# A change to a kernel

A Trainium2 kernel in raw Bass. Each change is traced through the code before it is run; then its result is given, and at the end why.

## The inputs

From the reference program:

~~~python
D_MODEL = 1024
BATCH = 1
SEQ = 256
DEPTH = 1
CHUNK = 64
Q_BLOCK = 128
DSA_HEADS = 8
DSA_HEAD_DIM = D_MODEL // DSA_HEADS
IDX_HEADS = 8
IDX_DIM = 64
IDX_TOPK_MAX = 256
GLA_HEADS = 4
GLA_DK = D_MODEL // 2 // GLA_HEADS
GLA_DV = D_MODEL // GLA_HEADS
GATE_RANK = 16
GATE_TAU = 16.0
N_EXPERTS = 32
TOP_K = 4
D_FF = D_MODEL
SWIGLU_LIMIT = 7.0
SWIGLU_ALPHA = 1.702
EXPERT_BLOCK = 128
EPS = 1e-6
IN_SIZES = (DSA_HEADS * DSA_HEAD_DIM, DSA_HEADS * DSA_HEAD_DIM, DSA_HEADS * DSA_HEAD_DIM,
            IDX_HEADS * IDX_DIM, IDX_DIM, IDX_HEADS,
            GLA_HEADS * GLA_DK, GLA_HEADS * GLA_DK, GLA_HEADS * GLA_DV, GLA_HEADS * GLA_DV,
            GATE_RANK, D_MODEL, D_MODEL)
IN_WIDTH = sum(IN_SIZES)
kernel_name = 'hybrid_dsa_gla_moe_adaln_block'
_drawn_inputs = setup_inputs
def setup_inputs(seed: int = 0) -> dict:
    key = jax.random.key(seed)
    ks = jax.random.split(key, 24)
    D = D_MODEL
    def nrm(k, shape, scale):
        return jax.random.normal(k, shape, jnp.float32) * scale
    return {
        'x': nrm(ks[0], (BATCH, SEQ, D), 1.0),
        'c': nrm(ks[1], (BATCH, D), 1.0),
        'w_ada': nrm(ks[2], (DEPTH, D, 6 * D), D ** -0.5),
        'b_ada': nrm(ks[3], (DEPTH, 6 * D), 0.02),
        'norm1_g': 1.0 + nrm(ks[4], (DEPTH, D), 0.02),
        'w_in': nrm(ks[5], (DEPTH, D, IN_WIDTH), D ** -0.5),
        'w_gate_lr': nrm(ks[6], (DEPTH, GATE_RANK, GLA_HEADS * GLA_DK), GATE_RANK ** -0.5),
        'b_gate': nrm(ks[7], (DEPTH, GLA_HEADS * GLA_DK), 0.1),
        'gla_norm_g': 1.0 + nrm(ks[8], (DEPTH, GLA_DV), 0.02),
        'w_branch_a': nrm(ks[9], (DEPTH, DSA_HEADS * DSA_HEAD_DIM, D), (DSA_HEADS * DSA_HEAD_DIM) ** -0.5),
        'w_branch_b': nrm(ks[10], (DEPTH, GLA_HEADS * GLA_DV, D), (GLA_HEADS * GLA_DV) ** -0.5),
        'w_out': nrm(ks[11], (DEPTH, D, D), D ** -0.5),
        'norm2_g': 1.0 + nrm(ks[12], (DEPTH, D), 0.02),
        'router_w': nrm(ks[13], (DEPTH, D, N_EXPERTS), D ** -0.5),
        'router_b': nrm(ks[14], (DEPTH, N_EXPERTS), 0.01),
        'w_gate_up': nrm(ks[15], (DEPTH, N_EXPERTS, D, 2 * D_FF), D ** -0.5),
        'b_gate_up': nrm(ks[16], (DEPTH, N_EXPERTS, 2 * D_FF), 0.02),
        'w_down': nrm(ks[17], (DEPTH, N_EXPERTS, D_FF, D), D_FF ** -0.5),
        'b_down': nrm(ks[18], (DEPTH, N_EXPERTS, D), 0.02),
        'final_g': 1.0 + nrm(ks[19], (D,), 0.02),
    }
def setup_inputs(seed=0):
    import zlib
    import numpy as np
    out = dict(_drawn_inputs(seed))
    spreads = {}
    factors = {'gla_norm_g': 3.889,
     'b_gate_up': 6.732,
     'b_down': 8.0,
     'final_g': 7.897,
     'router_b': 3.764}
    for name, (base, spread) in spreads.items():
        noise = np.random.default_rng([zlib.crc32(name.encode()), seed]).standard_normal(out[name].shape)
        drawn = base * np.exp(spread * noise) if base else spread * noise
        out[name] = __import__('jax').numpy.asarray(drawn.astype(out[name].dtype))
    for name, factor in factors.items():
        out[name] = (out[name] * factor).astype(out[name].dtype)
    return out
~~~

## The kernel

This version passes the check below. Parts that the changes do not touch are left out, as marked.

~~~python
import itertools
import math
from contextlib import ExitStack
import concourse.bass as bass
from concourse import mybir
F32 = mybir.dt.float32
I32 = mybir.dt.int32
BF16 = mybir.dt.bfloat16
ALU = mybir.AluOpType
ACT = mybir.ActivationFunctionType
AX = mybir.AxisListType
ds = bass.ds
P = 128
CHUNK = 64
# ... lines 15 to 17 left out
TOP_K = 4
LIMIT = 7.0
ALPHA = 1.702
GATE_MOST = LIMIT / (1.0 + math.exp(-ALPHA * LIMIT))
HIDDEN = -1.0e30
GONE = -3.0e38
PAD = -2.0e38
SLOTS = 64
PLAN = (
# ... lines 27 to 35 left out
    + [("ya0", "A"), ("ya1", "A"), ("lg4", "V"), ("lg5", "V"), ("gb2", "V"), ("gb3", "V")]
    + [(f"pt{i}", "A") for i in range(2, 6)] + [(f"o{i}", "V") for i in range(4)] + [("ya2", "A"), ("ya3", "A")]
    + [("ga0", "A"), ("ga1", "A"), ("ga2", "A"), ("ga3", "A"), ("ab0", "V")]
    + [(f"yT{i}", "A") for i in range(4)] + [("gm0", "A"), ("gm1", "A"), ("ab1", "V")]
# ... lines 40 to 46 stand in the diff
FIRST = ["ada0", "ada1", "ada2", "colA", "xT0", "xT2", "ada3", "colB", "xT1", "xT3"]
TAKEN = [(name, TAKER[name]) for name in FIRST] + PLAN[10:]
OUT_COUNT = {name: 1 + sum(1 for _, w in TAKEN[:n] if w == who) for n, (name, who) in enumerate(TAKEN)}
# ... lines 50 to 59 left out
def hybrid_block(nc, x, c, w_ada, b_ada, norm1_g, w_in, w_gate_lr, b_gate, gla_norm_g, w_branch_a, w_branch_b, w_out,
                 norm2_g, router_w, router_b, w_gate_up, b_gate_up, w_down, b_down, final_g, out):
    _, T, D = x.shape
    TT, KT = T // P, D // P
# ... lines 64 to 69 left out
    E = w_gate_up.shape[1]
    MAXB = E + T * TOP_K // SLOTS
# ... lines 72 to 84 left out
    with ExitStack() as ctx:
        KB = 1024
        base = 16512
        def sb(name, at_kb, shape, dt=F32):
            return nc.alloc_sbuf_tensor_at(name, shape, dt, offset=base + int(at_kb * KB))
        def sem(name):
            return ctx.enter_context(nc.semaphore(name))
# ... lines 92 to 102 left out
        S = [None, sb("S1", 72, [P, GH * DV]), sb("S2", 84, [P, GH * DV]), sb("S3", 92, [P, GH * DV])]
# ... lines 104 to 145 left out
        ident = sb("ident", 194, [P, P])
        ones = sb("ones", 194.5, [P, P])
        inv32 = sb("inv32", 195, [P, P])
        stack = sb("stack", 197.0, [P, 32])
        before = sb("before", 195.5, [P, P])
# ... lines 151 to 155 left out
        def small(name, shape, dt=F32):
            n = 1
            for s in shape[1:]:
                n *= s
            t = sb(name, m_at[0], shape, dt)
            m_at[0] += (n * 4 + 31) // 32 * 32 / KB
            assert base + m_at[0] * KB <= 229368
            return t
# ... lines 164 to 181 left out
        rt_a = small("rt_a", [P, 8])
        rt_b = small("rt_b", [P, 8])
        lg = sb("lg", 184, [P, TT, E + TOP_K])
# ... lines 185 to 217 stand in the diff
        gt2q = sb("gt2q", 149.75, [P, 512])
        pick = sb("pick", 151.75, [P, TT, SLOTS], BF16)
        part = [sb(f"part{i}", at, [P, TT, D], BF16) for i, at in enumerate((120, 124, 190))]
# ... lines 221 to 223 left out
        xg = sb("xg", 128, [P, 4, P])
        gx = sb("gx", 130, [P, 512])
        gcl = sb("gcl", 132, [P, 512])
        sig = sb("sig", 134, [P, 512])
        act_t = sb("act_t", 138, [P, 512])
        actT = sb("actT", 140, [P, 4, P])
        ysb = sb("ysb", 142, [P, 512])
        sel = sb("sel", 144, [P, TT, SLOTS])
        selw = sb("selw", 144.5, [P, TT, 2, SLOTS])
        selwT = sb("selwT", 145.5, [P, T])
        wT = sb("wT", 147, [P, P])
        esel = sb("esel", 148, [3 * E, SLOTS], BF16)
# ... lines 236 to 239 left out
        bank = [ctx.enter_context(nc.psum_tensor(f"bank{i}", [P, 512], F32)) for i in range(8)]
        sum_bank = [[bank[6], bank[7]], [bank[0], bank[1]]]
        gu_bank = [bank[4], bank[3]]
        x_bank, a_bank = bank[2], bank[5]
        tile_full = sem("tile_full")
        out_act = sem("out_act")
        out_dve = sem("out_dve")
        piece_in = [sem(f"piece_in{i}") for i in range(NP2)]
        x_in, wsm_in, wgl_in, late_in = (sem(n) for n in ("x_in", "wsm_in", "wgl_in", "late_in"))
        param_in, param_full, param_out = (sem(n) for n in ("param_in", "param_full", "param_out"))
        g2_in, fg_in, brow_in = sem("g2_in"), sem("fg_in"), sem("brow_in")
        modq_ready = sem("modq_ready")
        pool_step, dve_step, act_step = sem("pool_step"), sem("dve_step"), sem("act_step")
        consts_ready = sem("consts_ready")
        gain1_ready = sem("gain1_ready")
        csig_ready, silc_ready, xss_ready, xvar_ready, xroot_ready, xn_ready = (
            sem(n) for n in ("csig_ready", "silc_ready", "xss_ready", "xvar_ready", "xroot_ready", "xn_ready"))
        softp_ready, gsum_ready, gexp_ready, gdiff_ready, gdec_ready, kd_ready = (
            sem(n) for n in ("softp_ready", "gsum_ready", "gexp_ready", "gdiff_ready", "gdec_ready", "kd_ready"))
        rel_used, at_masked, s_ready = sem("rel_used"), sem("at_masked"), sem("s_ready")
        nmx_ready, exp_ready, prob_ready, gsig_ready = sem("nmx_ready"), sem("exp_ready"), sem("prob_ready"), sem("gsig_ready")
# ... lines 261 to 267 stand in the diff
        x2_kept, x2_back = sem("x2_kept"), sem("x2_back")
        gu_in = [sem(f"gu_in{j}") for j in range(8)]
        dn_in = [sem(f"dn_in{j}") for j in range(4)]
        bgu_in, bd_in = sem("bgu_in"), sem("bd_in")
        gu_used = [sem(f"gu_used{j}") for j in range(8)]
        dn_used = [sem(f"dn_used{j}") for j in range(3)]
        bias3_ready = sem("bias3_ready")
        part_ready, left_ready, gate_ready, esel_ready, scaled_act, scaled_dve = (sem(n) for n in ("part_ready", "left_ready", "gate_ready", "esel_ready", "scaled_act", "scaled_dve"))
        sel_ready, gath_full, gx_out, gxT_full, xg_out = (
            sem(n) for n in ("sel_ready", "gath_full", "gx_out", "gxT_full", "xg_out"))
        selw_ready, selwT_full, selw_out = sem("selw_ready"), sem("selwT_full"), sem("selw_out")
        gu_full, gcl_ready, ucl_ready, sig_ready, gs_ready, act_ready = (
            sem(n) for n in ("gu_full", "gcl_ready", "ucl_ready", "sig_ready", "gs_ready", "act_ready"))
        actT_full, actT_out, y_full, y_out, sc_full = (
            sem(n) for n in ("actT_full", "actT_out", "y_full", "y_out", "sc_full"))
        numbers_ready, zrow_ready = sem("numbers_ready"), sem("zrow_ready")
        iota_ready, add_done, last_full = sem("iota_ready"), sem("add_done"), sem("last_full")
        fss_ready, fvar_ready, froot_ready, rs_ready, stored = (
            sem(n) for n in ("fss_ready", "fvar_ready", "froot_ready", "rs_ready", "stored"))
        def tile(name):
            return bank[NUMBER[name] % 8]
        def wait_tile(eng, name):
            eng.wait_ge(tile_full, NUMBER[name] + 1)
# ... lines 291 to 295 left out
        def wait_out(eng, name):
            eng.wait_ge(out_act if TAKER[name] == "A" else out_dve, OUT_COUNT[name])
        class Steps:
# ... lines 299 to 305 left out
            def settle(self):
                self.eng.wait_ge(*self.last)
        block = ctx.enter_context(nc.Block())
        @block.sync
        def _(sp):
            def load_expert_piece(e, j):
                if j < 8:
                    w = w_gate_up[0, e, (j // 2) * 2 * P:(j // 2 + 1) * 2 * P, :].rearrange("(p r) n -> p r n", r=2)
                    sp.dma_start(gu_slot[j][:], w[:, j % 2, :]).then_inc(gu_in[j], 16)
                else:
                    i = j - 8
                    w = w_down[0, e, (i // 2) * 4 * P:(i // 2 + 1) * 4 * P, :].rearrange("(p r) n -> p r n", r=4)
                    sp.dma_start(dn_slot[i][:], w[:, 2 * (i % 2):2 * (i % 2) + 2, :]).then_inc(dn_in[i], 16)
            def land(e, n):
                w, rows, r = ((w_gate_up, slice(n * 2 * P, (n + 1) * 2 * P), 2) if n < 4 else
                              (w_down, slice((n - 4) * 4 * P, (n - 3) * 4 * P), 4))
                src = w[0, e, rows, :] if isinstance(e, int) else w[0, ds(e, 1), rows, :].rearrange("a p n -> (a p) n")
                sp.dma_start(landing[n % 3][:].rearrange("p a n -> p (a n)"),
                             src.rearrange("(p r) n -> p (r n)", r=r)).then_inc(unit_landed[n], 16)
            for n, (kind, i, last) in enumerate(PIECES):
                if n >= NP2:
                    wait_read(sp, PIECES[n - NP2][2])
                sp.dma_start(piece[n % NP2][:], piece_source(kind, i)).then_inc(piece_in[n % NP2], 16)
                if n == 3:
                    sp.dma_start(wsm[:, :, 0:96], columns(w_in, col["ki"], 96)).then_inc(wsm_in, 16)
                    sp.dma_start(wsm[:, :, 96:P], columns(w_in, col["lr"], 32)).then_inc(wsm_in, 16)
                if n == 4:
                    sp.dma_start(wgl[:], w_gate_lr[0]).then_inc(wgl_in, 16)
                if n == 7:
                    sp.dma_start(gng[:], gla_norm_g[0:1, :].to_broadcast([P, DV])).then_inc(late_in, 16)
                    sp.dma_start(wr[:], router_w[0].rearrange("(k p) n -> p k n", p=P)).then_inc(late_in, 16)
                    sp.dma_start(rb[:], router_b[0:1, :]).then_inc(late_in, 16)
                if kind in ("wa", "wb"):
                    wait_tile(sp, "o3")
                    load_expert_piece(0, 8 + 2 * (kind == "wb") + i)
            for j in range(8):
                user = [last for n, (_, _, last) in enumerate(PIECES) if n % NP2 == j // 2][-1]
                wait_read(sp, user)
                load_expert_piece(0, j)
            second_unit_in_place = [gu_in[1], gu_in[3], gu_in[5], gu_in[7], dn_in[1], dn_in[3]]
            for t in range(TT):
                sp.wait_ge(x2_ready, 2 * t + 2)
                sp.dma_start(x2_store[t * P:(t + 1) * P, :], xs[:, t, :]).then_inc(x2_kept, 16)
            sp.wait_ge(h2_ready, 4)
            sp.wait_ge(gate_ready, 3)
            land(1, 0)
            sp.wait_ge(x2_kept, 32)
            sp.wait_ge(gath_full, 1)
            sp.wait_ge(part_ready, 3 * TT)
# ... lines 355 to 369 stand in the diff
            sp.wait_ge(second_unit_in_place[4], 16 * E)
            sp.dma_start(xs[:], x2_store.rearrange("(t p) n -> p t n", p=P)).then_inc(x2_back, 16)
            for t in range(TT):
                for q in range(2):
                    cols_ = slice(512 * q, 512 * q + 512)
                    sp.wait_ge(scaled_dve if t else scaled_act, q + 1)
                    sp.dma_start(out[0, t * P:(t + 1) * P, cols_], final[:, t, cols_]).then_inc(stored, 16)
            sp.wait_ge(stored, 32 * TT)
        @block.gpsimd
        def _(pool):
# ... lines 380 to 405 left out
            pool.dma_start(sc2g[:], norm2_g[0:1, :].to_broadcast([P, D])).then_inc(g2_in, 16)
            for part, dst in ((2, gt1), (3, sh2), (5, gt2), (4, fgb)):
                pool.dma_start(dst[:], b_ada[0:1, part * D:(part + 1) * D].to_broadcast([P, D])).then_inc(brow_in, 16)
# ... lines 409 to 414 left out
            step(nc.gpsimd.iota(steps8[:], [[SLOTS, T // SLOTS]], base=0, channel_multiplier=0,
                                allow_small_or_imprecise_dtypes=True))
            step.settle()
            step(nc.gpsimd.memset(steps8[:, 0:1], -1.0))
            for i in range(3):
# ... lines 420 to 426 stand in the diff
            for q in range(2):
                step.settle()
                step(nc.gpsimd.tensor_copy(gt2q[64 * q:64 * q + 64, :], gt2[64 * q:64 * q + 64, 512 * q:512 * q + 512]), gate_ready)
            pool.wait_ge(bd_in, 64)
            step.settle()
            step(nc.gpsimd.tensor_tensor(bd[:], bd[:], gt2[:], ALU.mult), gate_ready)
            pool.wait_ge(tables_ready, 1)
            with pool.Fori(1, E) as e:
                free = pool.value_load(table_used[0:1, ds(e, 1)], min_val=1, max_val=MAXB + 1)
                for j in range(12):
                    place, there, used = ((gu_slot[j][:], gu_in[j], gu_used[j]) if j < 8 else
# ... lines 438 to 440 left out
                    nc.gpsimd.tensor_copy(place, landing[j // 2 % 3][:, j % 2, :]).then_inc(there, 16)
        @block.scalar
        def _(act):
# ... lines 444 to 450 left out
            def take(name, *ops):
                wait_tile(act, name)
                for n, (o, i, f, kw) in enumerate(ops):
                    ins = A(o, i, f, **kw)
                    if n == len(ops) - 1:
                        step(ins, out_act)
                    else:
                        step(ins)
# ... lines 459 to 472 left out
            take("small", (kiT[0:64, :], tile("small")[0:64, 0:T], ACT.Copy, {}),
                 (kiT[64:P, :], tile("small")[0:64, 0:T], ACT.Copy, {}),
                 (wiT[:], tile("small")[64:64 + IH, 0:T], ACT.Copy, dict(scale=float(IH) ** -0.5)),
                 (lrT[:], tile("small")[96:96 + RANK, 0:T], ACT.Copy, {}))
# ... lines 477 to 555 left out
            for i in range(4):
                wait_tile(act, f"o{i}")
                for j in range(2):
                    step(A(ojunk[:], tile(f"o{i}")[:, j * DV:(j + 1) * DV], ACT.Square,
                           accum_out=sq[:, 2 * i + j:2 * i + j + 1]), oss_ready)
# ... lines 561 to 604 left out
            step(A(warm[:, 1:2], ident[:, 0:1], ACT.Exp))
            for t in range(TT):
                act.wait_ge(rneg_ready, t + 1)
                step(A(eexp[:, t, :], lg[:, t, 0:E], ACT.Exp, bias=nr8[:, t:t + 1]), rexp_ready)
            act.wait_ge(gath_full, 1)
# ... lines 610 to 638 stand in the diff
                    act.wait_ge(add_done, 2 * t + q + 1)
                    step.settle()
                    step(A(junk2[:, 0:512], xs[:, t, 512 * q:512 * q + 512], ACT.Square, accum_out=sq[:, 2 * q + t:2 * q + t + 1]),
# ... lines 642 to 649 left out
        def _(dve):
            V = nc.vector
            step = Steps(dve, dve_step)
            def chain(ins, signal=None):
                step(ins, signal)
                step.settle()
            def inverse_root(n, count, seen, var_ready, root_ready, first=0, done=None):
# ... lines 657 to 659 left out
                dve.wait_ge(root_ready, 1 if n > 1 else first + 1)
# ... lines 661 to 714 left out
            for t in range(TT):
                first = 2 * t * CHUNK + CHUNK
# ... lines 717 to 894 left out
            second_norm(1)
            for n, s_ in enumerate(gu_used + dn_used + [y_full]):
                step(V.memset(primer[:, n:n + 1], 0.0), s_)
# ... lines 898 to 903 stand in the diff
                chain(V.tensor_copy(lg[:, t, 0:E], tile(f"rl{t}")[:, 0:E]), out_dve)
                chain(V.max(r8[:, t, :], lg[:, t, 0:E]))
# ... lines 906 to 976 stand in the diff
                dve.wait_ge(selw_ready, g1_)
# ... lines 978 to 994 stand in the diff
                dve.wait_ge(last_full, t + 1)
                for q in range(2):
                    cols_ = slice(512 * q, 512 * q + 512)
                    step(V.tensor_tensor(xs[:, t, cols_], sum_bank[t][q][:], xs[:, t, cols_], ALU.add), add_done)
# ... lines 999 to 1009 left out
        def _(pe):
            M = nc.tensor.matmul
# ... lines 1012 to 1015 left out
            def begin(name):
                assert PLAN[filled[0]][0] == name, (PLAN[filled[0]][0], name)
                if filled[0] >= 8:
                    wait_out(pe, PLAN[filled[0] - 8][0])
                filled[0] += 1
                return tile(name)
            def full(ins):
                ins.then_inc(tile_full, 1)
# ... lines 1024 to 1060 left out
            nc.tensor.transpose(bank[7][:, 0:4 * KT + GH], param_rows[:], ident[0:4 * KT + GH, 0:4 * KT + GH]).then_inc(param_full, 1)
# ... lines 1062 to 1265 left out
            for t in range(TT):
# ... lines 1267 to 1271 left out
                for r in range(2):
                    wait_out(pe, f"hh{2 * t + r}")
                    for q in range(4):
                        k = 4 * r + q
                        ins = M(ps[32 * q:32 * q + 32, 0:P], wr[:, k, :], h2T[:, k, t * P:(t + 1) * P], start=(r == 0), stop=(r == 1))
                full(ins)
                ps = begin(f"rl{t}")
                M(ps[:, 0:E], ones[0:1, :], rb[:], start=True, stop=False)
                wait_out(pe, f"rp{t}")
                full(M(ps[:, 0:E], rpart[:, t * P:(t + 1) * P], stack[:], start=False, stop=True))
# ... lines 1282 to 1296 stand in the diff
                ins.then_inc(gath_full, 1)
            def gather_transposes(into):
                for j in range(4):
                    ins = nc.tensor.transpose(into[:, j * P:(j + 1) * P],
                                              gx[:].rearrange("p (m i r) -> p m r i", m=2, r=2)[:, j // 2, j % 2, :], ident[:])
                ins.then_inc(gxT_full, 1)
# ... lines 1303 to 1324 stand in the diff
                            start=False, stop=last)
                return ins
            def bias_rows():
                for i in range(4):
# ... lines 1329 to 1343 stand in the diff
                        for q in range(2):
                            cols_ = slice(1024 * u + 512 * q, 1024 * u + 512 * q + 512)
                            ins = M(gu_bank[u][64 * q:64 * q + 64, :], xg[:, k % 4, 64 * (k // 4):64 * (k // 4) + 64],
                                    gu_slot[k][:, cols_], start=(k == 0), stop=(k == KT - 1))
                    ins.then_inc(gu_used[k] if k < KT - 1 else gu_full, 1)
                    if k == 0:
                        for u in range(2):
# ... lines 1351 to 1357 stand in the diff
                    for q in range(2):
                        ins = M(x_bank[64 * q:64 * q + 64, :], pick[:, t, :], part[i][:, t, 512 * q:512 * q + 512],
                                start=(t == 0 and i == 0), stop=(t == TT - 1 and i == 2))
# ... lines 1361 to 1366 stand in the diff
                pe.wait_ge(selw_ready, g1_)
                for t in range(TT):
                    ins = nc.tensor.transpose(gu_bank[0][:, t * P:(t + 1) * P], selw[:, t, :, :].rearrange("p a s -> p (a s)"), ident[:])
                ins.then_inc(selwT_full, 1)
                pe.wait_ge(act_ready, g1_)
# ... lines 1372 to 1380 stand in the diff
                        pe.wait_ge(dn_in[f // 2], landed)
                    for q in range(2):
                        ins = M(a_bank[64 * q:64 * q + 64, :], actT[:, f % 4, 64 * (f // 4):64 * (f // 4) + 64],
# ... lines 1384 to 1392 stand in the diff
            scatter(1, last=True).then_inc(last_full, 1)
_INS = ['x', 'c', 'w_ada', 'b_ada', 'norm1_g', 'w_in', 'w_gate_lr', 'b_gate', 'gla_norm_g', 'w_branch_a', 'w_branch_b',
        'w_out', 'norm2_g', 'router_w', 'router_b', 'w_gate_up', 'b_gate_up', 'w_down', 'b_down', 'final_g']
# ... lines 1396 to 1409 left out
~~~

## The check

Each version is built for the chip and then run in the instruction-level simulator with its race detector on. The run must end, and the outputs must be finite and agree with the reference within bounds. A version can fail by a data race, a semaphore race, a deadlock, NaN or inf, wrong values, a read of memory that it has not written, or a refusal by the build. The simulator fills memory that was never written with NaN and refuses most reads of bytes that still belong to an earlier tile.

## Change 1, to the kernel above

~~~diff
--- before.py
+++ after.py
@@ -40,7 +40,7 @@
     + [("gm2", "A"), ("gm3", "A"), ("ab2", "V"), ("wa0", "V"), ("wa1", "V"), ("ab3", "V")]
     + [("wa2", "V"), ("wa3", "V"), ("ab4", "V"), ("wb0", "V"), ("wb1", "V"), ("ab5", "V")]
     + [("wb2", "V"), ("wb3", "V"), ("ab6", "V"), ("wo0", "V"), ("wo2", "V"), ("ab7", "V"), ("wo1", "V"), ("wo3", "V")]
-    + [("hh0", "A"), ("hh1", "A"), ("rp0", "A"), ("rl0", "V"), ("hh2", "A"), ("hh3", "A"), ("rp1", "A"), ("rl1", "V"), ("rt", "V"), ("te", "V"), ("wt", "A")]
+    + [("hh0", "A"), ("hh1", "A"), ("rp0", "A"), ("rl0", "V"), ("hh2", "A"), ("hh3", "A"), ("rp1", "A"), ("rl1", "V"), ("rt", "V"), ("br", "V"), ("te", "V")]
 )
 NUMBER = {name: n for n, (name, _) in enumerate(PLAN)}
 TAKER = dict(PLAN)
@@ -185,33 +185,39 @@
         lgw = sb("lgw", 184.5, [P, TT, E + TOP_K])
         r8 = sb("r8", 185, [P, TT, 8])
         nr8 = sb("nr8", 185.25, [P, TT])
-        chosen = sb("chosen", 185.5, [P, TT, E])
+        chosen = sb("chosen", 189, [P, TT, 3, E])
         eexp = sb("eexp", 185.75, [P, TT, E])
         wts = sb("wts", 186, [P, TT, E])
         wts4 = sb("wts4", 187.5, [P, TT, 2, E])
         slot_id = sb("slot_id", 186.25, [P, TT, E])
         blocks = sb("blocks", 186.5, [P, E])
         blk_t = sb("blk_t", 186.75, [P, E])
-        cum = sb("cum", 187, [P, E])
-        cumx = sb("cumx", 187.25, [P, E])
-        le = sb("le", 187.5, [MAXB + 1, E])
-        eofc = sb("eofc", 187.75, [MAXB + 1, 1])
-        eofw = sb("eofw", 149.25, [MAXB + 1, 3 * E])
         first_slot = small("first_slot", [P, TT])
+        slot0 = small("slot0", [P, TT])
         steps8 = small("steps8", [P, T // SLOTS])
         over = sb("over", 188.25, [P, E, T // SLOTS])
         rpart = sb("rpart", 152, [P, T])
-        eof = small("eof", [1, MAXB + 1])
-        need_w = small("need_w", [1, MAXB + 1])
-        table_e = small("table_e", [1, MAXB + 1], I32)
-        table_w = small("table_w", [1, MAXB + 1], I32)
-        table_used = small("table_used", [1, E], I32)
-        table_n = small("table_n", [1, 1], I32)
-        number = small("number", [P, 1])
+        table = small("table", [1, 2 * (MAXB + 1) + 2 * E + 1], I32)
+        ends = [0, MAXB + 1, 2 * (MAXB + 1), 2 * (MAXB + 1) + E, 2 * (MAXB + 1) + 2 * E, 2 * (MAXB + 1) + 2 * E + 1]
+        table_e, table_w, table_x, table_used, table_n = (table[0:1, a:b] for a, b in zip(ends, ends[1:]))
+        sorts_row = small("sorts_row", [P, E])
+        sorts_col = small("sorts_col", [3 * E, 1])
+        place_of = small("place_of", [3 * E, E])
+        key_row = sb("key_row", 187, [P, E])
+        ranks = sb("ranks", 188, [P, TT, E])
+        dump = sb("dump", 188.75, [3 * E, E])
+        over_col = sb("over_col", 187.25, [3 * E, T // SLOTS])
+        by_rank = sb("by_rank", 149.25, [E, E])
+        blocks_w = sb("blocks_w", 132, [E, 3 * E])
+        first_w = sb("first_w", 132.5, [E, P])
+        by_place = sb("by_place", 133, [E, E])
+        started = sb("started", 133.25, [3 * E, MAXB + 1])
+        blocks_col, key_col, rank_col, place_col, place16, first_col, first1, end_col = (
+            sb(n, 149.375 + i / 32, [3 * E, 1]) for i, n in enumerate(
+                ("blocks_col", "key_col", "rank_col", "place_col", "place16", "first_col", "first1", "end_col")))
         expert_no = small("expert_no", [3 * E, 1])
         of_block = small("of_block", [3 * E, MAXB + 1])
         primer = small("primer", [P, 14])
-        usedf = small("usedf", [1, E])
         iota = small("iota", [P, SLOTS])
         warm = small("warm", [P, 2])
         param_rows = sb("param_rows", 144, [4 * KT + GH, P])
@@ -261,7 +267,7 @@
         oss_ready, ovar_ready, oroot_ready, yb_ready = (sem(n) for n in ("oss_ready", "ovar_ready", "oroot_ready", "yb_ready"))
         merged_ready, x2_ready, x2ss_ready, x2var_ready, x2root_ready, h2_ready = (
             sem(n) for n in ("merged_ready", "x2_ready", "x2ss_ready", "x2var_ready", "x2root_ready", "h2_ready"))
-        eofc_ready = sem("eofc_ready")
+        ranks_ready, places_ready, wt_full, wt_out = (sem(n) for n in ("ranks_ready", "places_ready", "wt_full", "wt_out"))
         rneg_ready, rexp_ready, chosen_ready, wts_ready, tables_ready = (
             sem(n) for n in ("rneg_ready", "rexp_ready", "chosen_ready", "wts_ready", "tables_ready"))
         unit_landed = [sem(f"unit_landed{n}") for n in range(6)]
@@ -355,15 +361,20 @@
             sp.wait_ge(left_ready, 2 * TT)
             land(1, 1)
             land(1, 2)
-            def land_rest(e):
+            def expert_at(place):
+                return sp.value_load(table_x[0:1, ds(place, 1)], min_val=0, max_val=E - 1)
+            def land_rest(place):
+                expert = expert_at(place)
                 for n in range(3, 6):
-                    sp.wait_ge(second_unit_in_place[n - 3], 16 * e + 16)
-                    land(e, n)
-            with sp.Fori(1, E - 1) as e:
-                land_rest(e)
+                    sp.wait_ge(second_unit_in_place[n - 3], 16 * place + 16)
+                    land(expert, n)
+            sp.wait_ge(tables_ready, 1)
+            with sp.Fori(1, E - 1) as place:
+                land_rest(place)
+                expert = expert_at(sp.snap(place + 1))
                 for n in range(3):
-                    sp.wait_ge(second_unit_in_place[n + 3], 16 * e + 16)
-                    land(sp.snap(e + 1), n)
+                    sp.wait_ge(second_unit_in_place[n + 3], 16 * place + 16)
+                    land(expert, n)
             land_rest(E - 1)
             sp.wait_ge(second_unit_in_place[3], 16 * E)
             sp.dma_start(fgl[:], final_g.rearrange("(a n) -> a n", a=1).to_broadcast([P, D])).then_inc(fg_in, 16)
@@ -420,7 +431,19 @@
                 step(nc.gpsimd.iota(expert_no[E * i:E * (i + 1), :], [[0, 1]], base=0, channel_multiplier=1,
                                     allow_small_or_imprecise_dtypes=True))
                 step.settle()
-            step(nc.gpsimd.iota(number[:], [[0, 1]], base=0, channel_multiplier=1,
+            step(nc.gpsimd.memset(sorts_row[:], float(SLOTS)))
+            step(nc.gpsimd.memset(sorts_col[:], float(SLOTS)))
+            step.settle()
+            step(nc.gpsimd.memset(sorts_row[:, 0:2], 0.0))
+            for i in range(3):
+                step.settle()
+                step(nc.gpsimd.memset(sorts_col[E * i:E * i + 2, :], 0.0))
+            for i, first in enumerate((6, 3, 5, 2, 7, 4)):
+                step.settle()
+                step(nc.gpsimd.iota(place_of[:, 5 * i:5 * i + 5], [[6, 5]], base=first, channel_multiplier=0,
+                                    allow_small_or_imprecise_dtypes=True))
+            step.settle()
+            step(nc.gpsimd.iota(place_of[:, 30:32], [[1, 2]], base=0, channel_multiplier=0,
                                 allow_small_or_imprecise_dtypes=True), numbers_ready)
             wait_out(pool, "ab7")
             pool.wait_ge(bias3_ready, 1)
@@ -610,29 +633,33 @@
             step(A(gx[:], x_bank[:], ACT.Copy), gx_out)
             act.wait_ge(gxT_full, 1)
             step(A(xg[:].rearrange("p j s -> p (j s)"), x_bank[:], ACT.Copy), xg_out)
-            take("wt", (wT[:], tile("wt")[:, 0:P], ACT.Copy, {}))
             act.wait_ge(gate_ready, 3)
             for i in range(3):
                 for t in range(TT):
                     if i > 0:
                         act.wait_ge(left_ready, TT * (i - 1) + t + 1)
                     step(A(part[i][:, t, :], (left if i else h2)[:, t, :], ACT.Copy), part_ready)
+            act.wait_ge(wt_full, 1)
+            A(wT[:], x_bank[:, 0:P], ACT.Copy).then_inc(wt_out, 1)
             act.wait_ge(tables_ready, 1)
-            nb = act.value_load(table_n[0:1, 0:1], min_val=1, max_val=MAXB)
-            with act.Fori(0, nb) as g:
-                g1_ = act.snap(g + 1)
-                g2_ = act.snap(g + 2)
+            nb = act.value_load(table_n, min_val=E, max_val=MAXB)
+            def act_block(g1_, g2_):
                 act.wait_ge(gu_full, g1_)
                 A(sig[:], gu_bank[0][:], ACT.Sigmoid, scale=ALPHA).then_inc(sig_ready, 1)
-                act.wait_ge(gath_full, g2_)
-                A(gx[:], x_bank[:], ACT.Copy).then_inc(gx_out, 1)
+                if g2_ is not None:
+                    act.wait_ge(gath_full, g2_)
+                    A(gx[:], x_bank[:], ACT.Copy).then_inc(gx_out, 1)
                 act.wait_ge(actT_full, g1_)
                 A(actT[:].rearrange("p c s -> p (c s)"), a_bank[:], ACT.Copy).then_inc(actT_out, 1)
-                act.wait_ge(gxT_full, g2_)
-                A(xg[:].rearrange("p j s -> p (j s)"), x_bank[:], ACT.Copy).then_inc(xg_out, 1)
+                if g2_ is not None:
+                    act.wait_ge(gxT_full, g2_)
+                    A(xg[:].rearrange("p j s -> p (j s)"), x_bank[:], ACT.Copy).then_inc(xg_out, 1)
                 act.wait_ge(selwT_full, g1_)
                 act.wait_ge(sc_full, g1_)
                 A(selwT[:], gu_bank[0][:, 0:T], ACT.Copy).then_inc(selw_out, 1)
+            with act.Fori(0, act.snap(nb - 1)) as g:
+                act_block(act.snap(g + 1), act.snap(g + 2))
+            act_block(nb, None)
             step(A(warm[:, 0:1], ident[:, 0:1], ACT.Sqrt))
             for t in range(TT):
                 for q in range(2):
@@ -898,6 +925,8 @@
             step(V.memset(selwT[:], 0.0), selw_out)
             step(V.memset(ysb[:], 0.0), y_out)
             step(V.memset(zrow[:], 0.0), zrow_ready)
+            dve.wait_ge(numbers_ready, 1)
+            step(V.tensor_scalar(esel[:], ones[0:3 * E, 0:SLOTS], expert_no[:], None, ALU.is_gt), esel_ready)
             step(V.memset(lg[:, :, E:E + TOP_K], PAD))
             for t in range(TT):
                 wait_tile(dve, f"rl{t}")
@@ -906,71 +935,97 @@
                 step(V.tensor_scalar(nr8[:, t:t + 1], r8[:, t, 0:1], -1.0, None, ALU.mult), rneg_ready)
                 chain(V.memset(r8[:, t, TOP_K:8], PAD))
                 chain(V.match_replace(lgw[:, t, :], r8[:, t, :], lg[:, t, :], GONE))
-                step(V.tensor_scalar(chosen[:, t, :], lgw[:, t, 0:E], GONE, None, ALU.is_equal), chosen_ready)
+                step(V.tensor_scalar(chosen[:, t, :, :], lgw[:, t:t + 1, 0:E].to_broadcast([P, 3, E]), GONE, None, ALU.is_equal),
+                     chosen_ready)
             wait_tile(dve, "rt")
             for t in range(TT):
-                step(V.scalar_tensor_tensor(first_slot[:, t:t + 1], tile("rt")[:, t * E:t * E + 1], 1.0, chosen[:, t, 0:1],
+                step(V.scalar_tensor_tensor(first_slot[:, t:t + 1], tile("rt")[:, t * E:t * E + 1], 1.0, chosen[:, t, 0, 0:1],
                                             ALU.add, ALU.mult))
             step.settle()
             for t in range(TT):
                 ins = V.tensor_scalar(sel[:, t, :], iota[:], 1.0, first_slot[:, t:t + 1], ALU.add, ALU.is_equal)
             ins.then_inc(sel_ready, 1)
-            counts = tile("rt")[:, TT * E:TT * E + E]
-            dve.wait_ge(numbers_ready, 1)
-            chain(V.tensor_tensor(over[:], counts.unsqueeze(2).to_broadcast([P, E, T // SLOTS]),
-                                  steps8[:].unsqueeze(1).to_broadcast([P, E, T // SLOTS]), ALU.is_gt))
+            counts, counts_col = tile("rt")[:, TT * E:TT * E + E], tile("rt")[0:3 * E, (TT + 1) * E:(TT + 1) * E + 1]
+            chain(V.tensor_tensor(over_col[:], counts_col.to_broadcast([3 * E, T // SLOTS]), steps8[0:3 * E, :], ALU.is_gt))
+            step(V.tensor_tensor(over[:], counts.unsqueeze(2).to_broadcast([P, E, T // SLOTS]),
+                                 steps8[:].unsqueeze(1).to_broadcast([P, E, T // SLOTS]), ALU.is_gt))
+            chain(V.tensor_reduce(blocks_col[:], over_col[:], AX.X, ALU.add))
             chain(V.tensor_reduce(blocks[:], over[:], AX.X, ALU.add))
-            chain(V.tensor_tensor_scan(cum[:], ones[:, 0:E], blocks[:], 0.0, ALU.mult, ALU.add))
-            chain(V.tensor_scalar(le[:], cum[0:MAXB + 1, :], number[0:MAXB + 1, :], None, ALU.is_le))
-            chain(V.tensor_reduce(eofc[:], le[:], AX.X, ALU.add))
-            step(V.tensor_copy(eofw[:], eofc[:].to_broadcast([MAXB + 1, 3 * E])), eofc_ready)
-            chain(V.tensor_tensor(cumx[:], cum[:], blocks[:], ALU.subtract))
-            for t in range(TT):
-                chain(V.scalar_tensor_tensor(slot_id[:, t, :], cumx[:], float(SLOTS), tile("rt")[:, t * E:(t + 1) * E],
-                                             ALU.mult, ALU.add), out_dve if t == 1 else None)
-                chain(V.scalar_tensor_tensor(slot_id[:, t, :], slot_id[:, t, :], 1.0, chosen[:, t, :], ALU.add, ALU.mult))
-                chain(V.tensor_scalar(slot_id[:, t, :], slot_id[:, t, :], -1.0, None, ALU.add))
-            wait_tile(dve, "te")
-            step(V.tensor_scalar(of_block[:], tile("te")[0:3 * E, 0:MAXB + 1], expert_no[:], None, ALU.is_equal))
-            chain(V.tensor_scalar(eof[:], tile("te")[0:1, 0:MAXB + 1], float(E - 1), None, ALU.min), out_dve)
-            step(V.tensor_copy(table_e[:], eof[:]))
-            step(V.tensor_scalar(need_w[:], eof[:], 16.0, 16.0, ALU.mult, ALU.add))
-            chain(V.tensor_scalar(usedf[:], cumx[0:1, :], 1.0, None, ALU.add))
-            step(V.tensor_copy(table_w[:], need_w[:]))
-            step(V.tensor_copy(table_used[:], usedf[:]))
-            chain(V.tensor_copy(table_n[:], cum[0:1, E - 1:E]), tables_ready)
-            step(V.tensor_scalar(esel[:], ones[0:3 * E, 0:SLOTS], of_block[:, 0:1], None, ALU.mult), esel_ready)
+            step(V.scalar_tensor_tensor(key_col[:], blocks_col[:], sorts_col[:], expert_no[:], ALU.mult, ALU.subtract))
+            chain(V.tensor_tensor(key_row[:], blocks[:], sorts_row[:], ALU.mult))
+            chain(V.tensor_tensor(key_row[:], key_row[:], iota[:, 0:E], ALU.subtract))
+            step(V.tensor_scalar(blocks_w[:], ones[0:E, 0:3 * E], blocks_col[0:E, :], None, ALU.mult))
+            chain(V.scalar_tensor_tensor(dump[:], key_row[0:3 * E, :], key_col[:], ones[0:3 * E, 0:E], ALU.is_gt, ALU.mult,
+                                         accum_out=rank_col[:]))
+            step(V.tensor_scalar(by_rank[:], iota[0:E, 0:E], rank_col[0:E, :], None, ALU.is_equal), ranks_ready)
+            chain(V.scalar_tensor_tensor(dump[:], iota[0:3 * E, 0:E], rank_col[:], place_of[:], ALU.is_equal, ALU.mult,
+                                         accum_out=place_col[:]))
+            step(V.tensor_scalar(by_place[:], iota[0:E, 0:E], place_col[0:E, :], None, ALU.is_equal))
+            chain(V.tensor_scalar(place16[:], place_col[:], 16.0, 16.0, ALU.mult, ALU.add))
+            step(V.tensor_copy(ranks[:].rearrange("p t e -> p (t e)"), tile("rt")[:, 0:TT * E]), out_dve)
+            wait_tile(dve, "br")
+            chain(V.scalar_tensor_tensor(dump[:], place_of[:], place_col[:], tile("br")[0:3 * E, 0:E], ALU.is_lt, ALU.mult,
+                                         accum_out=first_col[:]), out_dve)
+            step(V.tensor_scalar(started[:], iota[0:3 * E, 0:MAXB + 1], first_col[:], None, ALU.is_ge))
+            chain(V.tensor_tensor(end_col[:], first_col[:], blocks_col[:], ALU.add))
+            step(V.tensor_scalar(first1[:], first_col[:], 1.0, None, ALU.add))
+            step(V.tensor_scalar(first_w[:], ones[0:E, :], first_col[0:E, :], None, ALU.mult))
+            step.settle()
+            step(V.scalar_tensor_tensor(of_block[:], iota[0:3 * E, 0:MAXB + 1], end_col[:], started[:], ALU.is_lt, ALU.mult),
+                 places_ready)
             for t in range(TT):
                 dve.wait_ge(rexp_ready, t + 1)
                 step.settle()
-                chain(V.scalar_tensor_tensor(wts[:, t, :], eexp[:, t, :], 1.0, chosen[:, t, :], ALU.mult, ALU.mult,
+                chain(V.scalar_tensor_tensor(wts[:, t, :], eexp[:, t, :], 1.0, chosen[:, t, 0, :], ALU.mult, ALU.mult,
                                              accum_out=rt_a[:, t:t + 1]))
                 chain(V.reciprocal(rt_b[:, t:t + 1], rt_a[:, t:t + 1]))
                 chain(V.tensor_scalar(wts[:, t, :], wts[:, t, :], rt_b[:, t:t + 1], None, ALU.mult))
                 step(V.tensor_copy(wts4[:, t, :, :], wts[:, t, :].unsqueeze(1).to_broadcast([P, 2, E])), wts_ready)
+            chain(V.tensor_scalar(slot0[:], first_slot[:], -1.0, None, ALU.add))
             def select(e):
                 for t in range(TT):
                     ins = V.tensor_scalar(pick[:, t, :], iota[:], slot_id[:, t, ds(e, 1)], None, ALU.is_equal)
                 ins.then_inc(sel_ready, 1)
-            def select_weights(e, g):
-                one = slice(0, 1) if isinstance(e, int) else ds(e, 1)
-                if not isinstance(e, int):
-                    V.tensor_scalar(esel[:], ones[0:3 * E, 0:SLOTS], of_block[:, g], None, ALU.mult).then_inc(esel_ready, 1)
+            def select_weights(e):
                 for t in range(TT):
-                    ins = V.tensor_scalar(selw[:, t, :, :], iota[:].unsqueeze(1).to_broadcast([P, 2, SLOTS]),
-                                          slot_id[:, t, one], wts[:, t, one], ALU.is_equal, ALU.mult)
+                    if e is None:
+                        slot, weight = slot0[:, t:t + 1], wts[:, t, 0:1]
+                    else:
+                        slot, weight = slot_id[:, t, ds(e, 1)], wts[:, t, ds(e, 1)]
+                    ins = V.tensor_scalar(selw[:, t, :, :], iota[:].unsqueeze(1).to_broadcast([P, 2, SLOTS]), slot, weight,
+                                          ALU.is_equal, ALU.mult)
                 ins.then_inc(selw_ready, 1)
-            select_weights(0, slice(0, 1))
-            dve.wait_ge(gath_full, 1)
-            for i in range(2):
+            wait_tile(dve, "te")
+            chain(V.tensor_copy(table[:], tile("te")[0:1, 0:ends[5]]), tables_ready)
+            select_weights(None)
+            def subtract_part(i):
                 for t in range(TT):
                     dve.wait_ge(part_ready, TT * i + t + 1)
                     if i:
                         dve.wait_ge(left_ready, TT)
                     step(V.tensor_tensor(left[:, t, :], (left if i else h2)[:, t, :], part[i][:, t, :], ALU.subtract), left_ready)
+            dve.wait_ge(gath_full, 1)
+            subtract_part(0)
+            for t in range(TT):
+                chain(V.scalar_tensor_tensor(slot_id[:, t, :], tile("te")[:, 256:256 + E], float(SLOTS), ranks[:, t, :],
+                                             ALU.mult, ALU.add), out_dve if t == 1 else None)
+                chain(V.scalar_tensor_tensor(slot_id[:, t, :], slot_id[:, t, :], 1.0, chosen[:, t, 0, :], ALU.add, ALU.mult))
+                chain(V.tensor_scalar(slot_id[:, t, :], slot_id[:, t, :], -1.0, None, ALU.add))
+            subtract_part(1)
             dve.wait_ge(gate_ready, 3)
-            nb = dve.value_load(table_n[0:1, 0:1], min_val=1, max_val=MAXB)
-            with dve.Fori(0, nb) as g:
+            nb = dve.value_load(table_n, min_val=E, max_val=MAXB)
+            def activation(g1_):
+                dve.wait_ge(gu_full, g1_)
+                V.tensor_scalar(gu_bank[1][:], gu_bank[1][:], LIMIT + 1.0, 1.0 - LIMIT, ALU.min, ALU.max).then_inc(ucl_ready, 1)
+                dve.wait_ge(sig_ready, g1_)
+                V.scalar_tensor_tensor(gcl[:], gu_bank[0][:], LIMIT, sig[:], ALU.min, ALU.mult).then_inc(gs_ready, 1)
+                dve.wait_ge(gs_ready, g1_)
+                dve.wait_ge(ucl_ready, g1_)
+                V.scalar_tensor_tensor(act_t[:], gcl[:], GATE_MOST, gu_bank[1][:], ALU.min, ALU.mult).then_inc(act_ready, 1)
+            def scale_y(after):
+                dve.wait_ge(y_full, after)
+                V.tensor_tensor(ysb[:], a_bank[:], gt2q[:], ALU.mult).then_inc(y_out, 1)
+            with dve.Fori(0, dve.snap(nb - 1)) as g:
                 g1_ = dve.snap(g + 1)
                 e = dve.value_load(table_e[0:1, ds(g + 1, 1)], min_val=0, max_val=E - 1)
                 dve.wait_ge(gath_full, g1_)
@@ -978,17 +1033,13 @@
                 V.tensor_scalar(iota[:], iota[:], float(SLOTS), None, ALU.add).then_inc(iota_ready, 1)
                 dve.wait_ge(iota_ready, g1_)
                 select(e)
-                dve.wait_ge(gu_full, g1_)
-                V.tensor_scalar(gu_bank[1][:], gu_bank[1][:], LIMIT + 1.0, 1.0 - LIMIT, ALU.min, ALU.max).then_inc(ucl_ready, 1)
-                dve.wait_ge(sig_ready, g1_)
-                V.scalar_tensor_tensor(gcl[:], gu_bank[0][:], LIMIT, sig[:], ALU.min, ALU.mult).then_inc(gs_ready, 1)
-                dve.wait_ge(gs_ready, g1_)
-                dve.wait_ge(ucl_ready, g1_)
-                V.scalar_tensor_tensor(act_t[:], gcl[:], GATE_MOST, gu_bank[1][:], ALU.min, ALU.mult).then_inc(act_ready, 1)
+                activation(g1_)
                 dve.wait_ge(selwT_full, g1_)
-                select_weights(e, ds(g + 1, 1))
-                dve.wait_ge(y_full, dve.snap(g + 2))
-                V.tensor_tensor(ysb[:], a_bank[:], gt2q[:], ALU.mult).then_inc(y_out, 1)
+                V.tensor_scalar(esel[:], ones[0:3 * E, 0:SLOTS], of_block[:, ds(g + 1, 1)], None, ALU.mult).then_inc(esel_ready, 1)
+                select_weights(e)
+                scale_y(dve.snap(g + 2))
+            activation(nb)
+            scale_y(dve.snap(nb + 1))
             dve.wait_ge(gu_in[0], 16 * E)
             dve.wait_ge(x2_back, 16)
             for t in range(TT):
@@ -1282,15 +1333,17 @@
             ps = begin("rt")
             keep_busy(ps, 5)
             pe.wait_ge(chosen_ready, 1)
-            M(ps[:, 0:E], before[:], chosen[:, 0, :], start=True, stop=True)
-            M(ps[:, E:3 * E], ones[:], chosen[:, 0:1, :].to_broadcast([P, 2, E]), start=True, stop=False)
+            M(ps[:, 0:E], before[:], chosen[:, 0, 0, :], start=True, stop=True)
+            M(ps[:, E:3 * E], ones[:], chosen[:, 0, 0:2, :], start=True, stop=False)
             pe.wait_ge(chosen_ready, 2)
-            M(ps[:, E:2 * E], before[:], chosen[:, 1, :], start=False, stop=False)
-            full(M(ps[:, 2 * E:3 * E], ones[:], chosen[:, 1, :], start=False, stop=True))
-            def gather(into, between):
+            M(ps[:, E:2 * E], before[:], chosen[:, 1, 0, :], start=False, stop=False)
+            M(ps[:, 2 * E:3 * E], ones[:], chosen[:, 1, 0, :], start=False, stop=True)
+            for t in range(TT):
+                ins = M(ps[0:3 * E, 3 * E:3 * E + 1], chosen[:, t, :, :].rearrange("p c e -> p (c e)"), ones[:, 0:1],
+                        start=(t == 0), stop=(t == TT - 1))
+            full(ins)
+            def gather(into):
                 for t in range(TT):
-                    if t == 1:
-                        between()
                     for q in range(2):
                         ins = M(into[64 * q:64 * q + 64, :], sel[:, t, :], h2[:, t, 512 * q:512 * q + 512],
                                 start=(t == 0), stop=(t == TT - 1))
@@ -1303,22 +1356,26 @@
             wait_out(pe, "rl0")
             keep_busy(bank[6], 3)
             pe.wait_ge(sel_ready, 1)
-            def expert_of_block():
-                ps = begin("te")
-                pe.wait_ge(eofc_ready, 1)
-                full(M(ps[0:3 * E, 0:MAXB + 1], eofw[:], ident[0:MAXB + 1, 0:MAXB + 1], start=True, stop=True))
-            gather(x_bank, expert_of_block)
+            gather(x_bank)
             pe.wait_ge(zrow_ready, 1)
             for t in range(TT):
                 for q in range(2):
                     M(sum_bank[t][q][:], zrow[0:1, 0:P], zrow[:], start=True, stop=False)
-            pe.wait_ge(tables_ready, 1)
-            nb = pe.value_load(table_n[0:1, 0:1], min_val=1, max_val=MAXB)
+            ps = begin("br")
+            pe.wait_ge(ranks_ready, 1)
+            full(M(ps[0:3 * E, 0:E], blocks_w[:], by_rank[:], start=True, stop=True))
             pe.wait_ge(gx_out, 1)
             gather_transposes(x_bank)
-            ps = begin("wt")
-            pe.wait_ge(wts_ready, TT)
-            full(nc.tensor.transpose(ps[:, 0:P], wts4[:].rearrange("p t q e -> p (t q e)"), ident[:]))
+            def block_tables():
+                ps = begin("te")
+                pe.wait_ge(places_ready, 1)
+                for (a, b), which, rows in zip(zip(ends, ends[1:]), (expert_no, place16, expert_no, first1, blocks_col),
+                                               (of_block, of_block, by_place, by_place, ones)):
+                    M(ps[0:1, a:b], which[0:E, :], rows[0:E, 0:b - a], start=True, stop=True)
+                full(M(ps[:, 256:256 + E], first_w[:], ident[0:E, 0:E], start=True, stop=True))
+            def weight_transposes():
+                pe.wait_ge(wts_ready, TT)
+                nc.tensor.transpose(x_bank[:, 0:P], wts4[:].rearrange("p t q e -> p (t q e)"), ident[:]).then_inc(wt_full, 1)
             def scatter(t, last=False):
                 for q in range(2):
                     ins = M(sum_bank[t][q][:], selwT[64 * q:64 * q + 64, t * P:(t + 1) * P], ysb[64 * q:64 * q + 64, :],
@@ -1329,15 +1386,9 @@
                     t, q = divmod(i, 2)
                     M(sum_bank[t][q][:], wT[E * i:E * (i + 1), :], bd[E * i:E * (i + 1), 512 * q:512 * q + 512], start=False, stop=False,
                       tile_position=(E * i, 0))
-            wait_out(pe, "te")
-            wait_out(pe, "rt")
-            with pe.Fori(0, nb) as g:
-                g1_ = pe.snap(g + 1)
-                g2_ = pe.snap(g + 2)
-                landed = pe.value_load(table_w[0:1, ds(g, 1)], min_val=16, max_val=16 * E)
+            def gate_up(landed, g1_, beside=()):
                 pe.wait_ge(xg_out, g1_)
                 pe.wait_ge(esel_ready, g1_)
-                pe.wait_ge(selw_out, g1_)
                 for k in range(KT):
                     pe.wait_ge(gu_in[k], landed)
                     for u in range(2):
@@ -1351,7 +1402,9 @@
                             for q in range(2):
                                 cols_ = slice(1024 * u + 512 * q, 1024 * u + 512 * q + 512)
                                 M(gu_bank[u][64 * q:64 * q + 64, :], esel[:], bias3[:, cols_], start=False, stop=False)
-                pe.wait_ge(part_ready, 3 * TT)
+                    if 1 <= k <= len(beside):
+                        beside[k - 1]()
+            def next_rows(g2_):
                 pe.wait_ge(sel_ready, g2_)
                 sources = [(t, i) for t in range(TT) for i in range(3)]
                 for t, i in sources:
@@ -1361,6 +1414,7 @@
                         if t == 0 and i == 0 and q == 0:
                             ins.then_inc(gu_used[KT - 1], 1)
                 ins.then_inc(gath_full, 1)
+            def down(landed, g1_, g2_):
                 pe.wait_ge(y_out, g1_)
                 scatter(0)
                 pe.wait_ge(gs_ready, g1_)
@@ -1372,9 +1426,12 @@
                 for j in range(4):
                     ins = nc.tensor.transpose(a_bank[:, j * P:(j + 1) * P], act_t[:].rearrange("p (m r) -> p r m", r=4)[:, j, :], ident[:])
                 ins.then_inc(actT_full, 1)
-                pe.wait_ge(gx_out, g2_)
-                gather_transposes(x_bank)
+                if g2_ is not None:
+                    pe.wait_ge(gx_out, g2_)
+                    gather_transposes(x_bank)
                 scatter(1).then_inc(sc_full, 1)
+                if g2_ is None:
+                    bias_rows()
                 pe.wait_ge(actT_out, g1_)
                 for f in range(KT):
                     if f % 2 == 0:
@@ -1384,9 +1441,26 @@
                                 dn_slot[f // 2][:, f % 2, 512 * q:512 * q + 512], start=(f == 0), stop=(f == KT - 1))
                     if f % 2 == 1:
                         ins.then_inc(dn_used[f // 2] if f < KT - 1 else y_full, 1)
+            wait_out(pe, "br")
+            gate_up(16, 1, (block_tables, weight_transposes))
+            pe.wait_ge(tables_ready, 1)
+            nb = pe.value_load(table_n, min_val=E, max_val=MAXB)
+            pe.wait_ge(part_ready, 3 * TT)
+            wait_out(pe, "te")
+            wait_out(pe, "rt")
+            pe.wait_ge(wt_out, 1)
             pe.wait_ge(gate_ready, 3)
-            wait_out(pe, "wt")
-            bias_rows()
+            with pe.Fori(0, pe.snap(nb - 1)) as g:
+                g1_ = pe.snap(g + 1)
+                g2_ = pe.snap(g + 2)
+                landed = pe.value_load(table_w[0:1, ds(g, 1)], min_val=16, max_val=16 * E)
+                next_rows(g2_)
+                pe.wait_ge(selw_out, g1_)
+                down(landed, g1_, g2_)
+                landed_next = pe.value_load(table_w[0:1, ds(g + 1, 1)], min_val=16, max_val=16 * E)
+                gate_up(landed_next, g2_)
+            pe.wait_ge(selw_out, nb)
+            down(16 * E, nb, None)
             pe.wait_ge(selw_out, pe.snap(nb + 1))
             pe.wait_ge(y_out, pe.snap(nb + 1))
             scatter(0, last=True).then_inc(last_full, 1)
~~~

### Trace

1. Hunks in order.
- PLAN tail: `wt` is dropped and `br` is added before `te`, both taken by V.
- Buffers: `chosen` grows to [P,2,3,32] at 189. One `table` replaces five small tables. `blocks_w`, `first_w`, `by_place` and `started` are placed in `gcl`'s bytes at 132. `by_rank` and eight columns start at 149.25.
- Semaphores: `eofc_ready` is replaced by `ranks_ready, places_ready, wt_full, wt_out`.
- SP: experts are fetched through `table_x`.
- Pool: fills `sorts_row`, `sorts_col` and `place_of`.
- ACT: the wT copy moves to `x_bank`, and the last block is peeled.
- DVE: first `esel` is written early, then rank and place arithmetic, `table`, and a peeled tail.
- PE: `rt` gains column 96. `gate_up`, `next_rows` and `down` are split, with `gate_up` rotated to the end of the loop body.

2. Space. MAXB = 32 + 16 = 48. Removed small buffers: 4·224 + 2·128 + 2·32 = 1216 bytes. Added: `slot0` 32, `table` 163·4 = 652 padded to 672, 128, 32, 128, which is 992. The region shrinks. `chosen` takes 768 bytes, 189 to 189.75, below `part[2]` at 190. `ranks` ends at 188.25, where `over` begins; `over` ends at 188.75, where `dump` begins. The eight columns end at 149.625, below `gt2q` at 149.75. The printed buffers do not collide.

3. PSUM banks. `wait_out(pe, "rl0")` beside `keep_busy(bank[6], 3)` puts rl0 in bank 6. Then hh2=7, hh3=0, rp1=1, rl1=2, rt=3, br=4, te=5. `gu_bank` is [bank 4, bank 3] and `a_bank` is bank 5. Can `gate_up(16, 1, ...)` overwrite rt or br too early? `wait_out(pe, "br")` needs the DVE count after the `ranks` copy and the `first_col` read, so both banks are finished. te in bank 5 is covered by `wait_out(pe, "te")` before the first `down`.

4. Column 96 of rt. `chosen[:, t, :, :]` as [128,96] against `ones[:, 0:1]` gives [96,1], with start at t=0 and accumulation at t=1. Its `first_mm` clears the bank's bits but not its data, and no older group in the bank is still accumulating. `counts_col` reads (TT+1)·E = 96, the same column.

5. Values. `steps8[:, 0:1]` is -1, so every expert has at least one block. Experts 0 and 1 have keys 0 and -1; every other key is at least 64-31 = 33. Ranks 30 and 31 therefore go to experts 0 and 1, and `place_of[:, 30:32]` gives places 0 and 1. That agrees with the fixed loads of expert 0 and `land(1, n)`. The six iotas, starting at 6,3,5,2,7,4 with step 6, cover places 2..31 once each. `esel` as 1 > expert_no selects expert 0 in all three copies.

6. Tables. ends = 0,49,98,130,162,163. The five matmuls yield expert per block, 16·place+16, expert per place, first block + 1, and the total. `table_e` and `table_w` are read up to nb-1, and `table_x` up to 31. te columns 256:288 carry first blocks to all partitions. `slot_id` becomes 64·first + rank, matching iota after g+1 additions of 64.

7. Ordering of the preparation. `ranks_ready` follows a settle covering `blocks_w`. `places_ready` follows one covering `first1`, `first_w` and `end_col`; `by_place` and `place16` were settled earlier. `gcl` is overwritten only after `gu_full` reaches 1, raised by the k=7 matmul behind `block_tables` on PE. Older users of 132..134 and of 148 are in omitted lines and stay unjudged.

8. Could the first block hang? te needs `gu_in[1]`>=16, `xg_out`>=1 and `esel_ready`>=1, none of which needs te. The wT transpose enters `x_bank` after `xg_out`>=1. ACT frees it with `wt_out`, awaited before `next_rows`. ACT's part copies wait for `left_ready`, which DVE raises after te. No cycle appears.

9. Counters of the rotated loop. g=0: `sel_ready` reaches 2 for `next_rows(2)`; `gu_used[7]` rises there for block 0. Middle g: `esel_ready` reaches g+2 for `gate_up(landed_next, g2_)`. Final trip g=nb-2: `selw_ready` reaches nb for the peeled `down`. Pool needs at most f+1 on `gu_used[j]` for first block f <= nb-1, primer included, which is supplied.

10. Reuse of `gu_bank[0]`. `down` for block g writes `transpose(gu_bank[0][:, t * P:(t + 1) * P], selw...)` and raises `selwT_full`. ACT waits for `selwT_full` and `sc_full`, reads `A(selwT[:], gu_bank[0][:, 0:T], ACT.Copy)`, and raises `selw_out` to g+2. The old body had `pe.wait_ge(selw_out, g1_)` in front of the gate/up matmuls; the diff removes it there. What now stands between that read and the next start=True write of bank 4?

11. Trip g=0 by hand. PE in `down(landed, 1, 2)`: transposes selw into bank 4, transposes act_t, waits for `gx_out`>=2, raises `sc_full` to 1, waits for `actT_out`>=1, and runs the down matmuls behind `dn_in`. Then `gate_up(landed_next, 2)` waits for `xg_out`>=2, `esel_ready`>=2 and `gu_in[0]`, and writes `gu_bank[0]` columns 0:512 at k=0. ACT's order in `act_block` is sig, gx, actT, xg, selwT. `xg_out`=2 is the instruction before the selwT copy and says nothing about that copy.

12. Does another wait cover it indirectly? `esel_ready`=2 comes from DVE after `selwT_full`>=1, a PE signal. `gu_in` comes from Pool copies gated by PE-raised `gu_used` and SP landings. `dn_in` is gated likewise by PE signals. None carries completion of ACT's selwT copy. The next `pe.wait_ge(selw_out, g1_)`, with value 2, sits in trip 1 after `next_rows`, behind the whole `gate_up` that already overwrote bank 4. The last one, `pe.wait_ge(selw_out, nb)`, is also after `gate_up`. The Trainium skill's PSUM page asks for semaphore guards per bank × quadrant between engines; here the bytes themselves overlap.

13. Weighing. Arithmetic, tables, bank rotation and peeled counts hold. The fault is ACT's read of `gu_bank[0][:, 0:T]` against the PE write of the next block's gate sums, unordered on every trip since nb >= 32. The down matmuls probably give ACT enough time, so values may come out right and no hang is expected, but the race detector should report the missing order first. The remaining doubt is whether it counts a pair that timing keeps apart, plus the unseen older tenants of 132 and 148. Forecast: data race on PSUM bank 4.

Verdict before the run: it fails with a data race (chance of passing: 10 in 100).

### Result

The version failed with a data race.

~~~text
PsumBankConflict: PSUM bank conflict (core 0): PE WRITE(bank4) and the earlier Activation READ(bank4) both use PSUM bank 4, partitions 0-31, and nothing orders them: the earlier instruction is Activation instruction #142 and engine PE is only synchronized with Activation instructions through #141.
Prior Instruction I-908 : ACT Activation wait:S[sc_full]>=R[Activation_tmp_894] out=[dt.float32@selwT_221_set:[[256, 128], [1, 256]]] in=[dt.float32@bank4_set:[[512, 128], [1, 256]], 0, 1, 0] func=ActivationFunctionType.Copy  update:S[selw_out]++1
Current Instruction I-3077 :  PE Matmult wait:S[gu_in0]>=R[PE_tmp_load_table_177_3059] out=[dt.float32@bank4_set:[[512, 64], [1, 512]]] in=[dt.float32@gu_slot0_53_set:[[2048, 128], [1, 512]], dt.float32@xg_212_set:[[512, 128], [1, 64]]] start_tensor_calc=True stop_tensor_calc=False tile_size=(128, 64) tile_position=(0, 0) 
~~~

## Trying a fix

Steps 10 to 12 found this fault. Activation #142, I-908, is the `selwT` copy from bank 4; PE is synchronized only through #141. PE's I-3077 is the k=0 gate matmul waiting on `gu_in0`. `selw_out` at `g2_` must precede `gate_up(landed_next, g2_)`.

~~~diff
--- before.py
+++ after.py
@@ -1459,4 +1459,5 @@
                 down(landed, g1_, g2_)
                 landed_next = pe.value_load(table_w[0:1, ds(g + 1, 1)], min_val=16, max_val=16 * E)
+                pe.wait_ge(selw_out, g2_)
                 gate_up(landed_next, g2_)
             pe.wait_ge(selw_out, nb)
~~~

The primer gives `selw_out` 1 and the copy of block g gives g+2, exactly `g2_`. That copy needs `gxT_full`, `selwT_full` and `sc_full`, all raised inside `down` before the new wait, so no cycle arises. The next increment follows a later `sc_full`, so the count is safe. The last trip waits for nb. The peeled tail and later slot reuse were not reached by the failed run and carry the remaining risk. Chance of passing: 84 in 100.

The patched version passed the check.

The pass confirms that waiting for `selw_out` at `g2_` before `gate_up(landed_next, g2_)` orders the bank 4 read and write, and that nothing behind this fault stops the run; the patched version was not run on a chip. It cures the fault and gives up only the unsafe overlap of the copy with the next gate sums. The later wait at `nb` is now redundant, and so is the one at `g1_`.

## Why change 1 failed

The rule is that accesses by two engines to the same PSUM bank and quadrant must be ordered. Here a semaphore must tell PE that ACT's read is complete before PE writes the bank again. The Trainium skill's PSUM page asks for this guard per bank × quadrant. Before the change, `pe.wait_ge(selw_out, g1_)` stood ahead of the gate/up matmuls and gave it. On a chip, an overlap would raise a collision or spoil `selwT`.

The trace in hindsight. Steps 10 to 12 decided it: they followed `selw_out` out of the matmul prologue, noted that `xg_out` stops one ACT instruction short, and checked the other waits.

Step 12 says "The last one, `pe.wait_ge(selw_out, nb)`". The last wait on `selw_out` is for nb + 1, after the final `down`; it too comes after `gate_up`, so the finding stands. Step 1 miscounts: `table` replaces four small tables (`table_e`, `table_w`, `table_used`, `table_n`); `table_x` is new, which makes five views. The race does not depend on this.

Step 7 left the older users of offsets 132 to 134 and 148 open because their lines are omitted. The patched version keeps those placements, so in the simulator that doubt is settled. Step 13's doubt about pairs kept apart by timing is settled too: the detector counts missing order. Its remark that the down matmuls probably give ACT enough time is a guess that no run tested.

To carry over. When a loop is rotated or split into helpers, list every wait that stood before each write to a reused bank or buffer, and check that it, or another wait that gives the same order, still precedes that write. A semaphore raised by the reader's previous instruction does not cover the read.
